# A change to a kernel

A Trainium2 kernel in Tile. Each change is traced through the code before it is run; then its result is given, and at the end why.

## The inputs

From the reference program:

~~~python
D_MODEL = 1024
BATCH = 1
SEQ = 512
DEPTH = 1
CHUNK = 64
QBLK = 128
EPS = 1e-6
REC_HEADS = 4
REC_DK = 128
REC_DV = 128
REC_W = REC_HEADS * REC_DV
ATT_HEADS = 8
ATT_DH = 64
ATT_W = ATT_HEADS * ATT_DH
IDX_HEADS = 8
IDX_DIM = 64
TOPK_MAX = 256
NUM_BUCKETS = 32
MAX_DISTANCE = 128
N_GROUPS = 4
EXPERTS_PER_GROUP = 4
N_EXPERTS = N_GROUPS * EXPERTS_PER_GROUP
TOP_K_EXPERTS = 2
D_EXPERT = 512
MIX_W = REC_W + ATT_W
IN_SIZES = (REC_HEADS * REC_DK,
            REC_HEADS * REC_DK,
            REC_W,
            REC_W,
            ATT_W, ATT_W, ATT_W,
            IDX_HEADS * IDX_DIM,
            IDX_DIM,
            IDX_HEADS)
D_IN = int(sum(IN_SIZES))
IN_OFFSETS = tuple(int(o) for o in np.cumsum(IN_SIZES)[:-1])
kernel_name = 'hymba_hgrn2_dsa_hmoe_block'
_drawn_inputs = setup_inputs
def setup_inputs(seed: int = 0) -> dict:
    key = jax.random.key(seed)
    ks = jax.random.split(key, 24)
    f32 = jnp.float32
    def nrm(k, shape, s):
        return jax.random.normal(k, shape, f32) * s
    D = D_MODEL
    return {
        'x': nrm(ks[0], (BATCH, SEQ, D), 1.0),
        'c': nrm(ks[1], (BATCH, D), 1.0),
        'w_ada': nrm(ks[2], (DEPTH, D, 6 * D), 0.5 * D ** -0.5),
        'b_ada': nrm(ks[3], (DEPTH, 6 * D), 0.02),
        'norm1_g': 1.0 + nrm(ks[4], (DEPTH, D), 0.02),
        'norm2_g': 1.0 + nrm(ks[5], (DEPTH, D), 0.02),
        'w_in': nrm(ks[6], (DEPTH, D, D_IN), D ** -0.5),
        'lb_logits': nrm(ks[7], (DEPTH + 1, REC_HEADS * REC_DK), 0.5),
        'rec_out_g': 1.0 + nrm(ks[8], (DEPTH, REC_W), 0.02),
        'q_norm_g': 1.0 + nrm(ks[9], (DEPTH, ATT_DH), 0.02),
        'k_norm_g': 1.0 + nrm(ks[10], (DEPTH, ATT_DH), 0.02),
        'idx_k_norm_g': 1.0 + nrm(ks[11], (DEPTH, IDX_DIM), 0.02),
        'idx_k_norm_b': nrm(ks[12], (DEPTH, IDX_DIM), 0.02),
        'attn_out_g': 1.0 + nrm(ks[13], (DEPTH, ATT_W), 0.02),
        'rel_bias': nrm(ks[14], (NUM_BUCKETS, ATT_HEADS), 0.5),
        'w_out': nrm(ks[15], (DEPTH, MIX_W, D), MIX_W ** -0.5),
        'w_rg': nrm(ks[16], (DEPTH, D, N_GROUPS), D ** -0.5),
        'b_rg': nrm(ks[17], (DEPTH, N_GROUPS), 0.01),
        'w_re': nrm(ks[18], (DEPTH, D, N_EXPERTS), D ** -0.5),
        'b_re': nrm(ks[19], (DEPTH, N_EXPERTS), 0.01),
        'w1': nrm(ks[20], (DEPTH, N_EXPERTS, D, D_EXPERT), D ** -0.5),
        'w3': nrm(ks[21], (DEPTH, N_EXPERTS, D, D_EXPERT), D ** -0.5),
        'w2': nrm(ks[22], (DEPTH, N_EXPERTS, D_EXPERT, D), D_EXPERT ** -0.5),
    }
def setup_inputs(seed=0):
    import zlib
    import numpy as np
    out = dict(_drawn_inputs(seed))
    spreads = {}
    factors = {'norm1_g': 3.739,
     'norm2_g': 5.973,
     'lb_logits': 6.725,
     'rec_out_g': 8.0,
     'q_norm_g': 8.0,
     'k_norm_g': 8.0,
     'idx_k_norm_g': 5.014,
     'idx_k_norm_b': 5.299,
     'attn_out_g': 8.0,
     'b_rg': 8.0,
     'b_re': 8.0}
    for name, (base, spread) in spreads.items():
        noise = np.random.default_rng([zlib.crc32(name.encode()), seed]).standard_normal(out[name].shape)
        drawn = base * np.exp(spread * noise) if base else spread * noise
        out[name] = __import__('jax').numpy.asarray(drawn.astype(out[name].dtype))
    for name, factor in factors.items():
        out[name] = (out[name] * factor).astype(out[name].dtype)
    return out
~~~

## The kernel

This version passes the check below. Parts that the changes do not touch are left out, as marked.

~~~python
from contextlib import ExitStack
import numpy as np
import concourse.bass as bass
import concourse.tile as tile
from concourse import mybir
from concourse._compat import with_exitstack
F32 = mybir.dt.float32
F32R = mybir.dt.float32r
BF16 = mybir.dt.bfloat16
I32 = mybir.dt.int32
U32 = mybir.dt.uint32
AF = mybir.ActivationFunctionType
OP = mybir.AluOpType
# ... lines 14 to 16 left out
T, D, P = 512, 1024, 128
KT = D // P
# ... lines 19 to 22 left out
WPB = 3
WX = 1
RING = 4
DDB = 6
MWB = 5
EWB = 8
TMP = {"nl": 3, "pt": 4, "sq": 2, "zs": 2}
TMP2 = {"nl": 2, "oh": 3, "sq": 2, "zs": 2}
TAIL = "f0 s0 g0 r0 f1 s1 g1 r1 f2 s2 g2 r2 k0 q0 v0 f3 s3 g3 r3 k1 q1 v1 k2 q2 v2 k3 q3 v3"
CROSS = 200
SAME = 120
WINDOW = 100
RANKS = "split -2 use -2 iq -1 topk 4 unit 1 att 1 hgrn 3 level 4 rows 3 ada 5 load 5 out 6 pz 7 post 0 first 3 norm -3 hx -1"
ADA_LEAD = 3
LATE = 1000
# ... lines 38 to 44 stand in the diff
POST_D = 1,
EITHER_D, EITHER_P = 1100, 2400
LOADS1 = 28
LOADS2 = 34
IK_PIECE, IQ0, RF0, RQ0, RI0, RG0, AQ0, AK0, AV0 = 0, 1, 5, 9, 13, 17, 21, 25, 29
RANK = {_a: int(_b) for _a, _b in zip(RANKS.split()[::2], RANKS.split()[1::2])}
CST = {}
_off = 0
for _n, _w in (("ident", 128), ("tok", 4), ("tokT", 4), ("tri", 128), ("slot", 128), ("bo64", 128), ("sel2", 128), ("hmask", 448)):
    CST[_n] = (_off, _off + _w)
    _off += _w
CST_W, CST_N = CST["tokT"][1], _off
# ... lines 57 to 63 stand in the diff
class Desk:
    def __init__(self):
        self.free = dict.fromkeys(("pe", "act", "dve", "pool", "dma", "port"), 1700.0)
        self.at, self.last = 0.0, None
        self.tasks, self.done, self.taken, self.count = [], {}, {}, 0
    def engine(self, eng, name):
        return Engine(self, eng, name)
    def issue(self, name, cost, port=False):
        start = max(self.free[name], self.at + (CROSS if self.last != name else 0 if name == "pe" else SAME))
        if port:
            start = max(start, self.free["port"])
        self.free[name] = self.at = start + cost
        if port:
            self.free["port"] = self.at
        self.last = name
    def move(self, size=1.0):
        t = self.free["dma"] = max(self.free["dma"], self.at) + 1460 * size
        return t + LATE
    def spawn(self, gen, name, rank):
        self.count += 1
        self.tasks.append(Task(gen, name, RANK[rank], self.at, self.last, self.count))
    def mark(self, name):
        self.done[name] = self.at
    def start(self, s):
        w, t = s.wait, s.ready
        if isinstance(w, tuple):
# ... lines 90 to 93 left out
            return max(t, self.done[kind, i]) if (kind, i) in self.done else None
        if isinstance(w, list):
            for n in w:
                if n not in self.done:
                    return None
                t = max(t, self.done[n])
# ... lines 100 to 107 left out
    def run(self, *names):
        while self.tasks if not names else not all(n in self.done for n in names):
# ... lines 110 to 119 left out
    def step(self, s, t):
        if not isinstance(s.wait, (str, dict)):
            s.ready = t
        self.at, self.last = s.ready, s.last
        try:
            s.wait = s.gen.send(s.pick)
            s.ready, s.last = self.at, self.last
# ... lines 127 to 137 left out
class Engine:
    RATE = {"act": 0.84, "dve": 1.04, "pool": 2.3}
    def __init__(self, desk, eng, name):
        self.desk, self.eng, self.name = desk, eng, name
    def __getattr__(self, op):
# ... lines 143 to 145 left out
        def call(*a, **k):
# ... lines 147 to 154 left out
            if self.name == "pe":
# ... lines 156 to 158 left out
                elif w.dtype == BF16:
                    cost = max(0.4167 * n, 28.0)
                elif o.shape[0] == 32:
# ... lines 162 to 168 left out
                if op in ("max", "activation") or op.startswith("reduce"):
                    n = int(np.prod(a[1].shape[1:])) + 100 * ("accum_out" in k)
                if op.startswith("tensor_scalar") or op in ("memset", "tensor_copy"):
                    src = a[1] if op != "memset" else None
                    if self.name == "pool" or src is None or getattr(src, "space", None) != PSUM:
                        rate *= 0.52
                cost = 60 + n * rate
            self.desk.issue(self.name, cost, port)
# ... lines 177 to 183 stand in the diff
    sp = nc.sync
    act, dve, pool, pe = (desk.engine(e, n) for e, n in (
        (nc.scalar, "act"), (nc.vector, "dve"), (nc.gpsimd, "pool"), (nc.tensor, "pe")))
    ctx.enter_context(tc.manual_schedule())
    cp = ctx.enter_context(tc.tile_pool(name="cp", bufs=1))
    dp = ctx.enter_context(tc.tile_pool(name="dp", bufs=1, space=DRAM))
    wp = ctx.enter_context(tc.tile_pool(name="wp", bufs=WPB))
    ar = ctx.enter_context(tc.tile_pool(name="ar", bufs=1))
    mp = ctx.enter_context(tc.tile_pool(name="mp", bufs=1))
    mixer = ctx.enter_context(ExitStack())
# ... lines 194 to 196 left out
    def ring(name="raw"):
        return ar.tile([P, D], F32, tag="raw", name=name, bufs=RING)
    def bank(shape=None, tag="a"):
        return ps.tile(shape or [P, 512], F32, tag=tag, name=tag, bufs=BANKS[tag])
    def slot_bank(shape=None, tag="a"):
        yield tag, BANKS[tag]
        return bank(shape, tag), desk.take(tag)
    def slot_banks(shape=None, tag="a"):
        while True:
            yield tag, BANKS[tag]
            yield tag, BANKS[tag] - 1
            i = desk.taken.get(tag, 0) - BANKS[tag]
            if i < 0 or (tag, i) in desk.done:
                return [(bank(shape, tag), desk.take(tag)) for _ in range(2)]
# ... lines 211 to 213 left out
    def slot_tmp(tag, name, shape=None, dtype=F32):
        yield tag, area[0][1][tag]
        return tmp(tag, name, shape, dtype), desk.take(tag)
    def slot_work(name, bufs, shape=None):
        yield name, bufs
        return work(name, shape, bufs), desk.take(name)
# ... lines 220 to 222 left out
    act.dma_start(vc, vec)
    act.dma_start(cs, cst[:, 0:CST_W])
# ... lines 225 to 230 left out
    def V(n, j=None):
        a, b = VEC[n]
        return vc[:, a:b] if j is None else vc[:, a + j:a + j + 1]
    ident = C("ident")
    eps = cp.tile([P, 1], F32, name="eps")
    dve.memset(eps, EPS)
    ones = cp.tile([P, P], F32, name="ones")
    dve.memset(ones, 1.0)
# ... lines 239 to 241 left out
    modD = dp.tile([8, 512], F32, name="modD")
# ... lines 243 to 247 left out
    def tmp(tag, name, shape=None, dtype=F32):
        own, bufs = area[0]
        return own.tile(shape or [P, T], dtype, tag=tag, name=name, bufs=bufs[tag])
# ... lines 251 to 253 left out
    pair = [None] * KT
    fresh = lambda kt, name, dtype=F32: place4(f"B{kt}", [P, 2, T], dtype, name)
    def set_mix(kt, v):
        yield "act"
        pair[kt] = fresh(kt, "mix", F32R)
        act.copy(pair[kt][:, 0], v)
        eng = yield from either(0.5)
        eng.tensor_tensor(pair[kt][:, 1], v, pair[kt][:, 0].bitcast(F32), op=OP.subtract)
        mark(("mix", kt))
    cT = cp.tile([P, 8], F32, name="cT")
    act.activation(cT, V("c"), AF.Exp, scale=-1.0)
    dve.tensor_scalar(cT, cT, 1.0, None, op0=OP.add)
    dve.reciprocal(cT, cT)
    dve.tensor_tensor(cT, cT, V("c"), op=OP.mult)
    order = [IK_PIECE] + [IQ0 + j for j in range(4)]
    for s in TAIL.split():
        order.append({"k": AK0, "q": AQ0, "v": AV0, "r": RI0, "f": RF0, "s": RQ0, "g": RG0}[s[0]] + int(s[1]))
    NZ = len(order)
    stream = [w_in[i] for i in order] + [w_out[i] for i in range(8)]
    raws, halves = {}, {}
    def fetch(n):
        if n < len(stream):
            raws[n] = ring()
            sp.dma_start(raws[n], stream[n])
# ... lines 278 to 285 stand in the diff
                rv = raw.rearrange("p (k c) -> p k c", k=2)
# ... lines 287 to 293 stand in the diff
                wl = wp.tile([P, D], F32R, tag="wl", name="wl")
            act.copy(wh, raw)
            eng = yield from either(1.0)
            eng.tensor_tensor(wl, raw, wh.bitcast(F32), op=OP.subtract)
            halves[n] = wh, wl
            mark(("split", n))
            fetch(n + RING)
    g1b = mp.tile([P, D], F32, tag="g1b", name="g1b")
    hx = [None] * KT
    hp = ExitStack()
    hd = hp.enter_context(tc.tile_pool(name="hd", bufs=1))
    cB = hd.tile([P, 8, 32], F32, name="cB")
    dve.tensor_copy(cB, cT[:, :, None].to_broadcast([P, 8, 32]))
    sel4 = hd.tile([P, 1], F32, name="sel4")
    dve.reduce_sum(sel4, ident[:, 0:P:32], axis=AX)
    sc1 = hd.tile([P, KT], F32, name="sc1")
    dve.tensor_scalar(sc1, V("sc1b"), 1.0, None, op0=OP.add)
    gs1 = hd.tile([P, KT], F32, name="gs1")
    sh1 = hd.tile([P, KT], F32, name="sh1")
    xt, chunk = [], {}
    for i in range(4):
        xt.append(hd.tile([P, 2, T], F32, name="xt", bufs=4))
        sp.dma_start(xt[i].rearrange("p a b -> p (a b)"), xT[i])
        desk.done["xt", i] = desk.move()
# ... lines 318 to 321 left out
    def chunk_gen():
        for k in range(KT):
            yield [("chunk", k - 3)] * (k > 2)
            chunk[k] = hd.tile([P, KT, 2 * P], F32, name="chunk", bufs=3)
            sp.dma_start(chunk[k].rearrange("p a b -> p (a b)"), w_ada1[k])
            desk.done["ada1", k] = desk.move(2.0)
            if k < RING:
                fetch(k)
            if k == RING:
                sp.dma_start(relb, rel)
                sp.dma_start(t5s, t5)
                sp.dma_start(ts.rearrange("p a b -> p (a b)"), cst[:, CST["tri"][0]:CST["slot"][1]])
                desk.done["line0"] = desk.move(0.3)
    def square_gen():
        acc = hd.tile([P, T], F32, name="accx")
        for i in range(4):
# ... lines 338 to 342 left out
            for j in range(2):
                if i + j:
                    dve.tensor_tensor(acc, sq[:, 0] if i == 0 else acc, sq[:, j], op=OP.add)
        ms, mb = yield from slot_bank()
        yield "pe"
        pe.matmul(ms, ones, acc, start=True, stop=True)
# ... lines 349 to 352 left out
    def norm1_gen():
        for k in range(KT):
            yield [("ada1", k)]
            bk, mb = yield from slot_bank()
            for j in range(KT):
                yield "pe"
                g = j % 4
                pe.matmul(bk[32 * g:32 * g + 32, 0:256], cB[:, j], chunk[k][:, j], start=j < 4, stop=j > 3)
# ... lines 361 to 363 left out
            act.copy(row.rearrange("p a b -> p (a b)"), bk[:, 0:256])
            yield "pe"
            for i in range(2):
                pe.matmul(bk[:, 256 + i:257 + i], row[:, i], sel4, start=True, stop=True)
            yield "dve"
            dve.tensor_scalar(gs1[:, k:k + 1], bk[:, 256:257], sc1[:, k:k + 1], V("n1g", k), op0=OP.add, op1=OP.mult)
            dve.tensor_scalar(sh1[:, k:k + 1], bk[:, 257:258], V("sh1b", k), None, op0=OP.add)
            mark(mb)
            spawn(hx_gen(k), ("hx", k), "hx")
    def hx_gen(k):
# ... lines 374 to 381 left out
        dve.scalar_tensor_tensor(hx[k][:, 1], v, sh1[:, k:k + 1], hx[k][:, 0].bitcast(F32), op0=OP.add,
                                 op1=OP.subtract)
    def line_gen():
# ... lines 385 to 388 left out
        pool.tensor_scalar_mul(own0, ident, -float(T))
        pool.tensor_tensor(own0, own0, trib, op=OP.add)
        line = hd.tile([8, 640], F32, name="line")
        for c0, c1 in ((0, 512), (512, 640)):
            pl, mb = yield from slot_bank()
# ... lines 394 to 399 left out
    def mm3(o, ah, al, bh, bl, start, stop):
        pe.matmul(o, ah, bh, start=start, stop=False)
        pe.matmul(o, ah, bl, start=False, stop=False)
        pe.matmul(o, al, bh, start=False, stop=stop)
    def mm3_halves(outs, a, ca, b, cb, stop):
        for sa, sb in ((0, 0), (0, 1), (1, 0)):
            for i, o in enumerate(outs):
                r = slice(64 * i, 64 * i + 64)
                pe.matmul(o, a[r, sa, ca], b[r, sb, cb], start=sa + sb == 0, stop=stop and sa == 1)
    def z_gen(ns, tag):
        for n in ns:
            i = order[n]
            yield [("split", n)]
            z, me = yield from slot_bank(tag=tag)
            wh, wl = halves.pop(n)
            for k in range(KT):
                yield [("hx", k)]
                yield "pe"
                kc = slice(k * P, (k + 1) * P)
                mm3(z, wh[:, kc], wl[:, kc], hx[k][:, 0], hx[k][:, 1], k == 0, k == KT - 1)
# ... lines 420 to 428 left out
        desk.free[e] = t
    desk.at, desk.last = 4000, None
# ... lines 431 to 437 left out
    run("line", *[("hx", k) for k in range(KT)])
    hp.close()
    for j in range(4):
        pool.dma_start(lineR[2 * j:2 * j + 2], lineD[2 * j:2 * j + 2, None, :].to_broadcast([2, P, 640]))
# ... lines 442 to 444 left out
    recs = rp.enter_context(tc.tile_pool(name="recs", bufs=1, side="right"))
    area[0] = heads, TMP
    csm = heads.tile([P, 256], F32, name="csm")
    sp.dma_start(csm, cst[:, CST["bo64"][0]:CST["sel2"][1]])
    hmask = recs.tile([P, 448], F32, name="hmask")
    sp.dma_start(hmask, cst[:, CST["hmask"][0]:])
    hmask = hmask.bitcast(U32)
    idm = ident.bitcast(U32)
# ... lines 453 to 455 left out
    dve.tensor_copy(identb, ident)
# ... lines 457 to 464 left out
    def ik_gen(j, z, zn):
        zs, me = yield from slot_tmp("zs", "zs")
        yield "act"
        act.copy(zs, z)
        mark(zn)
        mu, mb = yield from slot_bank()
        yield "pe"
        pe.matmul(mu, on128[0:64], zs[0:64], start=True, stop=True)
        pw, wb = yield from slot_bank([P, 4, P])
        yield "pe"
        for t in range(4):
            pe.transpose(pw[:, t], zs[:, t * P:(t + 1) * P], ident)
        xc, mx = yield from slot_tmp("zs", "xc")
        sq, ms = yield from slot_tmp("sq", "sq")
        yield "dve"
        dve.scalar_tensor_tensor(xc[0:64], mu[0:64], -2.0, zs[0:64], op0=OP.mult, op1=OP.add)
# ... lines 481 to 487 left out
        va, mb = yield from slot_bank()
# ... lines 489 to 495 left out
        dve.tensor_scalar(xc[0:64], xc[0:64], V("ikg")[0:64], V("ikb")[0:64], op0=OP.mult, op1=OP.add)
        mark(ms)
        yield "act"
        for o in (0, 64):
            act.copy(ikT[o:o + 64, 0], xc[0:64])
# ... lines 501 to 503 left out
        mark(mx)
    scores = keys("scores", [P, 1024], F32)
    score = [None, heads.tile([P, 256], F32, name="score1"), scores[:, 0:384], scores[:, 512:1024]]
    def iq_gen(j, z, zn):
        iqT = pair[4 + j] = fresh(4 + j, "iq", F32R)
        yield "act"
        act.copy(iqT[:, 0], z)
# ... lines 511 to 513 left out
        yield ["ik"] + ([("iq", j - 1, 3)] if j else [])
        for b in range(1, 4):
# ... lines 516 to 518 left out
            mm3_halves([pp[:, :n] for pp, _ in banks], iqT, slice(b * P, (b + 1) * P), ikT, slice(0, n), True)
            for i, (pp, me) in enumerate(banks):
                spawn(score_gen(j, b, i, pp, me), ("iq", j, b, i), "iq")
        yield [("iq", j, b, i) for b in range(1, 4) for i in range(2)]
        mark(("iq", j, 3))
    def score_gen(j, b, i, pp, me):
# ... lines 525 to 535 left out
        else:
            dve.scalar_tensor_tensor(score[b], r[:, :n], w, score[b], op0=OP.mult, op1=OP.add)
# ... lines 538 to 551 left out
    lbm = cp.tile([P, 4], F32, name="lbm")
    dve.tensor_tensor(lbm, V("lb0"), V("lb1"), op=OP.max)
    dve.tensor_tensor(lbc[:, 0], V("lb0"), lbm, op=OP.subtract)
    dve.tensor_tensor(lbc[:, 1], V("lb1"), lbm, op=OP.subtract)
    act.activation(lbc, lbc, AF.Exp)
    dve.tensor_tensor(lbm, lbc[:, 0], lbc[:, 1], op=OP.add)
    dve.reciprocal(lbm, lbm)
    dve.tensor_tensor(lbc[:, 0], lbc[:, 0], lbm, op=OP.mult)
# ... lines 560 to 566 stand in the diff
    for a in atn:
        pool.memset(a, 0.0)
    fT, vR = [None] * 4, [None] * 4
    def sigmoid(z):
        s, me = yield from slot_tmp("nl", "sg")
        yield "act"
        act.activation(s, z, AF.Exp, scale=-1.0)
        yield "act"
        act.activation(s, s, AF.Ln, bias=ones[:, 0:1])
# ... lines 576 to 579 left out
    def rf_gen(h, z, zn):
# ... lines 581 to 583 left out
        dve.tensor_scalar(fT[h], s, lbc[:, 1, h:h + 1], lbc[:, 0, h:h + 1], op0=OP.mult, op1=OP.add)
        mark(me)
    def rq_gen(h, z, zn):
        s, me = yield from sigmoid(z)
        pair[h] = fresh(h, "qg")
        dve.tensor_tensor(pair[h][:, 0], z, s, op=OP.mult)
        mark(me)
        mark(zn)
    def rg_gen(h, z, zn):
# ... lines 593 to 595 left out
        dve.scalar_tensor_tensor(pair[h][:, 1], z, V("recg", h), s, op0=OP.mult, op1=OP.mult)
        mark(me)
        mark(zn)
    def value_gen(z, zn, dst, name, need):
        zs, me = yield from slot_tmp("zs", "zs")
        yield "act"
        act.copy(zs, z)
        mark(zn)
        yield need
        pv, mb = yield from slot_bank([P, 4, P])
        yield "pe"
        for t in range(4):
            pe.transpose(pv[:, t], zs[:, t * P:(t + 1) * P], ident)
# ... lines 609 to 611 left out
        act.copy(v, pv)
        mark(mb)
        dst(v)
    def ri_gen(h, z, zn):
        return value_gen(z, zn, lambda v: vR.__setitem__(h, v), "v", [("hgrn", h - 2)] * (h > 1))
    def level_gen(l, k, q, qf, b, an):
        m = 1 << l
        if l == 0:
            lt, rt = k, qf.rearrange("p (s c) -> p s c", s=4)
        else:
            dd, me = yield from slot_work("dd", DDB)
            bv = b.rearrange("p (n c) -> p n c", c=2 * m)
            dv = dd.rearrange("p (n c) -> p n c", c=2 * m)
# ... lines 625 to 627 left out
            eng.tensor_tensor(dv, bv, bv[:, :, m - 1:m].to_broadcast([P, T // (2 * m), 2 * m]), op=OP.subtract)
# ... lines 629 to 634 left out
            lt = dd
            rt = dd.rearrange("p (s n c) -> p s n c", s=4, c=2 * m)[:, :, :, m:]
        pg, mb = yield from slot_bank([P, 4, 64])
# ... lines 638 to 646 left out
        else:
# ... lines 648 to 654 left out
            dve.copy_predicated(ov, mv[:, None].to_broadcast([P, 4, n, m]), gv)
# ... lines 656 to 659 left out
    def hgrn_gen(h):
        yield [(c, h) for c in "fqg"] + [("hgrn", h - 2)] * (h > 1)
        f, q, g = fT[h], pair[h][:, 0], pair[h][:, 1]
# ... lines 663 to 666 left out
        qf = work("qf", [P, T // 2])
        yield "dve"
        dve.tensor_tensor(qf, q[:, 1::2], f[:, 1::2], op=OP.mult)
        k = f
        dve.tensor_scalar(k, f, -1.0, 1.0, op0=OP.mult, op1=OP.add)
        for t in range(4):
            tt = slice(t * P, (t + 1) * P)
            dve.tensor_tensor_scan(b[:, tt], ones, lf[:, tt], 0.0, OP.mult, OP.add)
        mark(ml)
        an = atn[h % 2]
        for l in range(7):
            spawn(level_gen(l, k, q, qf, b, an), ("level", h, l), "level")
        spawn(end_gen(h, k, q, b, an), ("state", h), "hgrn")
        eb = ebs[h] = work("eb")
        yield "act"
        act.activation(eb, b, AF.Exp)
        mark(("eb", h))
        yield [("state", h)]
        S = carry[h]
        yield "dve"
        dve.tensor_tensor(eb[:, P:], q[:, P:], eb[:, P:], op=OP.mult)
# ... lines 688 to 691 left out
        for t in range(4):
            tt = slice(t * P, (t + 1) * P)
# ... lines 694 to 712 left out
    def end_gen(h, k, q, b, an):
        dd, me = yield from slot_work("dd", DDB)
# ... lines 715 to 727 left out
        keT = work("keT", [P, 3, P])
# ... lines 729 to 733 left out
        for t in range(4):
            tt = slice(t * P, (t + 1) * P)
# ... lines 736 to 745 left out
        S = carry[h] = work("S", [P, 3, P])
        yield "dve"
        dve.tensor_copy(S[:, 0], pS[:, 0])
        for t in (1, 2):
            dve.scalar_tensor_tensor(S[:, t], S[:, t - 1], ebs[h][:, t * P + 127:t * P + 128], pS[:, t],
                                     op0=OP.mult, op1=OP.add)
        mark(mb)
    kT, qT, vT = [None] * 4, [None] * 4, [None] * 4
    def qk_gen(j, lst, g, z, zn):
# ... lines 755 to 757 left out
        ms, mb = yield from slot_bank()
# ... lines 759 to 772 left out
        act.copy(lst[j][:, 0], sq)
# ... lines 774 to 778 left out
    def pair_gen(j, b, u, Wb, den, nmx, PT, nls):
# ... lines 780 to 782 left out
        if MASK_P[b]:
            for i, (nl, _) in enumerate(nls):
                yield "pool"
                pool.tensor_tensor(nl[:, :n], adds[i], negm[:, NOFF[b]:NOFF[b] + n], op=OP.add)
# ... lines 787 to 789 left out
        mm3_halves([pl[:, :n] for pl, _ in banks], qT[j], slice(b * P, (b + 1) * P), kT[j], slice(0, n), MASK_P[b])
# ... lines 791 to 793 left out
        for i in range(2):
            spawn(unit_gen(j, b, i, u, den, nmx, PT, *nls[i], *banks[i], adds[i]), ("unit", j, b, i), "unit")
    def unit_gen(j, b, i, u, den, nmx, PT, nl, mn, pl, mb, add):
        n = NB[b]
        yield "dve"
        dve.tensor_tensor_reduce(nl[:, :n], pl[:, :n], add, 1.0, 3e38, OP.add, OP.min, nmx[:, b, i:i + 1])
# ... lines 800 to 807 left out
        mp_ = desk.take("pt")
        pt, mb = yield from slot_bank([P, 4, P])
        yield "pe"
        for kc in range(b + 1):
            pe.transpose(pt[:, kc], nl[:, kc * P:(kc + 1) * P], ident)
        mark(mn)
        eng, cp_ = (act, act.copy) if i else (dve, dve.tensor_copy)
# ... lines 815 to 818 left out
        if i:
            yield [("unit", j, b, 0)]
            yield "pe"
            for kc in range(b + 1):
                for s in range(2):
                    pe.matmul(u[64 * s:64 * s + 64, b * P:(b + 1) * P], vT[j][:, kc, 64 * s:64 * s + 64],
                              PT[b, s][:, kc * P:(kc + 1) * P], start=kc == 0, stop=kc == b)
            mark(PT["mark", b, 0])
            mark(PT["mark", b, 1])
    def attend_gen(j):
# ... lines 829 to 832 left out
        desk.at = desk.move()
# ... lines 834 to 836 left out
        u, mu = yield from slot_bank(tag="u")
        PT = {}
        for b in range(4):
# ... lines 840 to 842 left out
            spawn(pair_gen(j, b, u, Wb, den, nmx, PT, nls), ("pair", j, b), "unit")
        yield [("den", j, b, i) for b in range(4) for i in range(2)]
        pd, mb = yield from slot_bank([P, 4, P])
        yield "pe"
        for b in range(4):
            pe.transpose(pd[0:2, b], den[:, b], ident)
        d2, md = yield from slot_work("d2", 1, [2, T])
# ... lines 850 to 856 left out
        ms, mb = yield from slot_bank()
# ... lines 858 to 862 left out
        act.activation(sq, ms, AF.Ln)
        act.activation(sq, sq, AF.Exp, scale=-0.5)
        mark(mb)
        yield "dve"
        dve.scalar_tensor_tensor(sq, u, V("attg", j), sq, op0=OP.mult, op1=OP.mult)
        mark(mu)
        yield from set_mix(4 + j, sq)
        mark(me)
# ... lines 871 to 894 stand in the diff
                    dve.scalar_tensor_tensor(acc, t, cT[:, k:k + 1], acc, op0=OP.mult, op1=OP.add)
# ... lines 896 to 917 stand in the diff
            pieces += [(w1, e, q) for q in range(4)] + [(w3, e, q) for q in range(4)]
        if e:
            pieces += [(w2, e - 1, q) for q in range(4)]
    NP = len(pieces)
    early = mw = None
    spots = [lambda: early.tile([P, D], F32, tag="w", name="w", bufs=EWB)] * EWB
    spots += [lambda: mw.tile([P, D], F32, tag="w", name="w", bufs=MWB)] * MWB
    spots += [ring] * RING
    spots += [lambda: mp.tile([P, D], F32, tag="g1b", name="w"), lambda: place4("A7", [P, D], F32, "w")]
# ... lines 927 to 930 left out
    held, split_w = {}, {}
    def load(n, eng=sp):
        if n < NP and n not in held:
            src, e, q = pieces[n]
            held[n] = spots[n % NS]()
            eng.dma_start(held[n], src[e][:, q * D:(q + 1) * D])
    def loads(n):
        for i in range(n):
# ... lines 939 to 945 stand in the diff
            load(n)
            desk.at = max(desk.at, desk.move() - 2000)
            yield None
    kinds = [(IK_PIECE, ik_gen, lambda j: "ik", "iq"), (IQ0, iq_gen, lambda j: ("iq", j), "iq"),
             (RF0, rf_gen, lambda j: ("f", j), "use"), (RQ0, rq_gen, lambda j: ("q", j), "use"),
             (RI0, ri_gen, lambda j: ("v_r", j), "use"), (RG0, rg_gen, lambda j: ("g", j), "use"),
             (AQ0, lambda j, *z: qk_gen(j, qT, qgn, *z), lambda j: ("aq", j), "use"),
             (AK0, lambda j, *z: qk_gen(j, kT, V("kg"), *z), lambda j: ("ak", j), "use"),
             (AV0, av_gen, lambda j: ("av", j), "use")]
# ... lines 955 to 962 stand in the diff
    for t in range(4):
        sp.dma_start(xm[t], x[t * P:(t + 1) * P, :])
        desk.done["x", t] = desk.move()
    gs2b, sh2b, g2b = (place4(f"A{4 + i}", [P, D], F32, n) for i, n in enumerate(("gs2b", "sh2b", "g2b")))
    rbb = mp.tile([P, 20], F32, name="rbb")
    wr = mp.tile([P, KT, 20], F32, name="wr")
    L = mp.tile([P, 4, 24], F32, name="L")
    pool.memset(L, LOW)
# ... lines 971 to 973 left out
    pool.dma_start(rbb, bass.AP(tensor=rb.tensor, offset=rb.offset, ap=[[0, P], [1, 20]]))
    pool.dma_start(wr.rearrange("p k c -> p (k c)"), w_r)
    def rows_gen():
        yield ["ada1"]
        mod_rows(gs2b, 4)
        mod_rows(sh2b, 2)
        mod_rows(g2b, 6)
        n2b = place4("A7", [P, D], F32, "n2b")
        sp.dma_start(n2b, bass.AP(tensor=n2g.tensor, offset=n2g.offset, ap=[[0, P], [1, D]]))
        desk.at = desk.move()
        yield "dve"
        dve.scalar_tensor_tensor(gs2b, gs2b, 1.0, n2b, op0=OP.add, op1=OP.mult)
        pc, mo = yield from slot_bank(tag="o")
        for kh in range(2):
            shT, m1 = yield from slot_tmp("zs", "shT")
            gsT, m2 = yield from slot_tmp("zs", "gsT")
            for src, dst in ((sh2b, shT), (gs2b, gsT)):
                pt, mb = yield from slot_bank([P, 4, P])
                yield "pe"
                for k in range(4):
                    pe.transpose(pt[:, k], src[:, (4 * kh + k) * P:(4 * kh + k + 1) * P], ident)
                yield "act"
                act.copy(dst, pt.rearrange("p a b -> p (a b)"))
# ... lines 997 to 1005 left out
            dve.tensor_tensor(w4, w4, gc.to_broadcast([P, 4, 20]), op=OP.mult)
            mark(m2)
        yield "dve"
        dve.tensor_tensor(cb, pc[:, 0:20], rbb, op=OP.add)
        mark(mo)
    h2s, routed, px = [None] * 4, {}, []
    def out_gen():
        nonlocal mw, sel, oh0, pair2
        for half in range(2):
            if half:
                yield [("att", j) for j in range(4)] + ["rows", "early"]
                gp.close()
                mw = ctx.enter_context(tc.tile_pool(name="mw", bufs=1, reuse_waits="tile"))
                area[0] = mw, TMP2
                loads(EWB + MWB)
                for n, w, v in (("g1", 8, -MARK), ("gm", 8, None), ("em", 16, None), ("e8", 8, None),
                                ("e2", 8, -MARK), ("er", 16, None)):
                    routed[n] = mw.tile([P, 4, w], F32, name=n)
                    if v:
                        pool.memset(routed[n], v)
                sel = mw.tile([P, 4, 16], BF16, name="sel")
                oh0 = tmp("sq", "oh0", [P, 4, P])
                pair2 = mw.tile([P, 4, 16, 5], BF16, name="pair")
# ... lines 1029 to 1055 stand in the diff
        yield "dve"
        dve.tensor_tensor(xm[t][:, cc], xm[t][:, cc], o, op=OP.add)
        mark(mz)
    sel = oh0 = pair2 = None
    def post_gen(t):
        yield [("add", 1, 0, t)] + [("post", t - 2)] * (t > 1)
        if t > 1:
            yield [("place", t - 2)]
        h2 = (place4(f"B{t}", [P, D], F32, "h2") if t < 2 else
              mw.tile([P, D], F32, tag=("yo", "xe")[t - 2], name="h2"))
        hT = place4(f"B{2 + t % 2}", [P, KT, P], F32, "hT")
        pr, mr = yield from slot_bank([P, 20], tag="uo"[t % 2])
        for kh in range(2):
            if kh:
                yield [("add", 1, 1, t)]
            cc = slice(512 * kh, 512 * kh + 512)
            spawn(norm_gen(t, kh, h2), ("norm", t, kh), "post")
            pt, mb = yield from slot_bank([P, 4, P])
            yield "pe"
            for k in range(4):
                pe.transpose(pt[:, k], xm[t][:, (kh * 4 + k) * P:(kh * 4 + k + 1) * P], ident)
            if kh:
                mark(("turned", t))
            eng, cp_ = (dve, dve.tensor_copy) if kh in POST_D else (act, act.copy)
# ... lines 1080 to 1083 left out
            for k in range(4 * kh, 4 * kh + 4):
                pe.matmul(pr, hT[:, k], wr[:, k], start=k == 0, stop=k == KT - 1)
# ... lines 1086 to 1090 left out
        dve.scalar_tensor_tensor(L[:, t, 4:], pr, ss2[:, t:t + 1], cb, op0=OP.mult, op1=OP.add)
        mark(mr)
        spawn(store_gen(t, h2), ("store", t), "post")
        r = routed
        for f in (lambda: dve.reduce_max(r["g1"][:, t, 0:1], L[:, t, 4:8], axis=AX),
# ... lines 1096 to 1098 left out
                  lambda: dve.tensor_tensor(r["em"][:, t].rearrange("p (g e) -> p g e", g=4),
                                            L[:, t, 8:].rearrange("p (g e) -> p g e", g=4),
                                            r["gm"][:, t, 4:8, None].to_broadcast([P, 4, 4]), op=OP.add),
# ... lines 1102 to 1107 left out
        p0, mb = yield from slot_bank([P, 1])
# ... lines 1109 to 1116 left out
    def norm_gen(t, kh, h2):
        cc = slice(512 * kh, 512 * kh + 512)
        sc, me = yield from slot_tmp("nl", "sc")
        yield "act"
        act.activation(sc, xm[t][:, cc], AF.Square, accum_out=hsq[:, t, kh:kh + 1])
# ... lines 1122 to 1127 left out
        else:
            yield "dve"
            dve.tensor_scalar(hsq[:, t, 0:1], hsq[:, t, 0:1], 1.0 / D, EPS, op0=OP.mult, op1=OP.add)
    def store_gen(t, h2):
# ... lines 1132 to 1140 left out
        pool.tensor_tensor(h2, h2, sh2b, op=OP.add)
        act.dma_start(h2D[t * P:(t + 1) * P, :], h2)
        act.dma_start(out[t * P:(t + 1) * P, :], xm[t])
    def first_gen():
        yield ["out", ("store", 0), ("sel", 0), ("turned", 3)] + [("add", 1, 1, t) for t in range(4)]
        for _ in range(2):
            t, _m = yield from slot_bank([P, 4, P], "z")
            px.append(t)
            yield "pe"
            pe.matmul(px[-1], onesb, trib[:, 0:1, None].to_broadcast([P, 4, P]), start=True, stop=False)
        for t in range(4):
            yield [("store", t), ("sel", t)] + [("pr", 3)] * (t > 0)
            for k in range(KT):
# ... lines 1154 to 1156 left out
    spawn(rows_gen(), "rows", "rows")
    spawn(out_gen(), "out", "out")
    spawn(first_gen(), "first", "first")
# ... lines 1160 to 1162 left out
    idx = mw.tile([P, 16], I32, name="idx")
    wts = mw.tile([P, 16], F32, name="wts")
    posb = mw.tile([P, 4, 16], BF16, name="posb")
# ... lines 1166 to 1169 left out
    def add_rows(y, ix):
        pool.indirect_dma_start(out=out, out_offset=bass.IndirectOffsetOnAxis(ap=ix, axis=0),
                                in_=y, in_offset=None, bounds_check=T - 1, oob_is_err=False, compute_op=OP.add)
    def gather(e):
        XE[e] = mw.tile([P, D], F32, tag="yo" if e == 1 else "xe", name="xe")
# ... lines 1175 to 1197 left out
    dve.tensor_tensor(comb, comb, w.to_broadcast([P, 4, 16]), op=OP.mult)
# ... lines 1199 to 1210 left out
    def split2(n):
        if n >= NP or n in split_w:
            return
        raw = held[n]
        own = mw if n % (WPB + WX) >= WPB else wp
        wh = own.tile([P, D], F32R, tag="wh", name="wh", bufs=WX if own is mw else WPB)
        wl = own.tile([P, D], F32R, tag="wl", name="wl", bufs=WX if own is mw else WPB)
        act.copy(wh, raw)
        dve.tensor_tensor(wl, raw, wh.bitcast(F32), op=OP.subtract)
# ... lines 1220 to 1250 left out
    def up(e, w, mid=None):
        xh, xl = XT[e]
        o = pq.tile([P, 512], F32, tag=f"h{w}", name="h")
        for n in range(4):
            if n == 2 and mid:
                mid()
            wh, wl = piece()
# ... lines 1258 to 1277 left out
    def down(e, mid=None):
        a, b = HT.pop(e)
        o = [pq.tile([P, 512], F32, tag=f"y{c}", name="y") for c in range(2)]
        for k in range(4):
            wh, wl = piece()
            for c in range(2):
                cc = slice(512 * c, 512 * c + 512)
# ... lines 1285 to 1288 left out
        for c in range(2):
            cc = slice(512 * c, 512 * c + 512)
            dve.scalar_tensor_tensor(y[:, cc], o[c], wts[:, e:e + 1], g2b[:, cc], op0=OP.mult, op1=OP.mult)
        add_rows(y, idx[:, e:e + 1])
    def further():
# ... lines 1294 to 1299 left out
        for c in range(1, 4):
            with tc.For_i(0, 16) as e:
# ... lines 1302 to 1317 left out
                xT = mw.tile([P, KT, P], F32, tag="w", name="xTf", bufs=MWB)
                for kh in range(2):
                    pt = pq.tile([P, 4, P], F32, tag="t", name="pt", bufs=2)
                    for k in range(4):
                        pe.transpose(pt[:, k], xe[:, (kh * 4 + k) * P:(kh * 4 + k + 1) * P], ident)
                    act.copy(xT[:, kh * 4:kh * 4 + 4], pt)
                hs = []
                for src in (w1, w3):
                    o = pq.tile([P, 512], F32, tag=f"h{src is w3:d}", name="h")
                    for n in range(4):
                        raw = mw.tile([P, D], F32, tag="w", name="raw", bufs=MWB)
                        sp.dma_start(raw, src[one].rearrange("e p c -> (e p) c")[:, n * D:(n + 1) * D])
                        for i in range(2):
                            k = 2 * n + i
                            pe.matmul(o, xT[:, k], raw[:, 512 * i:512 * i + 512], start=k == 0, stop=k == KT - 1)
# ... lines 1333 to 1336 left out
                hT = mw.tile([P, 4, P], F32, tag="w", name="hTf", bufs=MWB)
                pt = pq.tile([P, 4, P], F32, tag="t", name="pt", bufs=2)
                for k in range(4):
                    pe.transpose(pt[:, k], s[:, k * P:(k + 1) * P], ident)
                act.copy(hT, pt)
                o = [pq.tile([P, 512], F32, tag=f"y{i}", name="y") for i in range(2)]
                for k in range(4):
                    raw = mw.tile([P, D], F32, tag="w", name="raw", bufs=MWB)
                    sp.dma_start(raw, w2[one].rearrange("e p c -> (e p) c")[:, k * D:(k + 1) * D])
                    for i in range(2):
                        pe.matmul(o[i], hT[:, k], raw[:, 512 * i:512 * i + 512], start=k == 0, stop=k == 3)
                y = mw.tile([P, D], F32, tag="yo", name="yo", bufs=1)
                for i in range(2):
                    cc = slice(512 * i, 512 * i + 512)
                    dve.scalar_tensor_tensor(y[:, cc], o[i], wt, g2b[:, cc], op0=OP.mult, op1=OP.mult)
# ... lines 1352 to 1381 left out
def _constants():
    c = np.zeros((P, CST_N), np.float32)
    def put(n, a):
        o = CST[n][0]
        c[:a.shape[0], o:o + a.shape[1]] = a
    s = np.arange(P)[:, None]
    put("ident", np.eye(P))
    put("bo64", (s // 64 == s.T // 64) / 64.0)
# ... lines 1390 to 1394 left out
    put("hmask", hm.reshape(P, 448))
    put("tri", s < s.T)
    put("sel2", np.arange(2)[:, None] == s.T // 64)
    put("tok", s + P * np.arange(4)[None])
    put("tokT", s + P * np.arange(4)[None] - T)
    put("slot", np.broadcast_to(np.arange(P)[None], (P, P)))
# ... lines 1401 to 1407 left out
    t5 = (np.arange(32)[:, None] == bucket[None]).astype(np.float32)
    return c, t5
def _layout(a):
    f = {}
    f["x"] = a["x"][0]
    f["xT"] = f["x"].T.reshape(4, 2, P, T).transpose(0, 2, 1, 3).reshape(4, P, 2 * T)
    f["w_ada"] = a["w_ada"][0]
    wa = f["w_ada"][:, :2 * D].reshape(KT, P, 2, KT, P)[:, :, ::-1]
    f["w_ada1"] = wa.transpose(3, 1, 0, 2, 4).reshape(KT, P, 2 * D)
    wi = a["w_in"][0]
    def piece(cols):
        return cols.reshape(KT, P, P).transpose(1, 0, 2).reshape(P, KT * P)
    ik = np.concatenate([wi[:, 4096:4168], np.zeros((D, 56), wi.dtype)], axis=1)
    offs = [(3584, 4), (512, 4), (0, 4), (1024, 4), (1536, 4), (2048, 4), (2560, 4), (3072, 4)]
    f["w_in"] = np.stack([piece(ik)] + [piece(wi[:, o + P * j:o + P * j + P]) for o, n in offs for j in range(n)])
    wo = a["w_out"][0].reshape(2, 2, 2, P, 2, 512).transpose(0, 4, 1, 3, 2, 5)
    f["w_out"] = wo.reshape(8, P, D)
    f["w_r"] = np.concatenate([a["w_rg"][0], a["w_re"][0]], axis=1).reshape(KT, P, 20).transpose(1, 0, 2).reshape(P, 160)
    for n, kt, w in (("w1", 8, 512), ("w3", 8, 512), ("w2", 4, 1024)):
        f[n] = a[n][0].reshape(16, kt, P, w).transpose(0, 2, 1, 3).reshape(16, P, kt * w)
    v = np.zeros((P, VEC_W), np.float32)
    def put(n, b):
        v[:, VEC[n][0]:VEC[n][1]] = b.reshape(VEC[n][1] - VEC[n][0], P).T
    ba = a["b_ada"][0].reshape(6, D)
    put("c", a["c"][0])
    put("sh1b", ba[0])
    put("sc1b", ba[1])
    put("n1g", a["norm1_g"][0])
    put("lb0", a["lb_logits"][0])
    put("lb1", a["lb_logits"][1])
    put("recg", a["rec_out_g"][0])
# ... lines 1439 to 1452 stand in the diff
    arrays = _layout({n: np.asarray(a) for n, a in inputs.items()})
    nc = bacc.Bacc("TRN2", target_bir_lowering=False, num_devices=1)
    args = [nc.dram_tensor(f"in_{n}_dram", arrays[n].shape, mybir.dt.from_np(arrays[n].dtype),
                           kind="ExternalInput").ap() for n in _INS]
    out = nc.dram_tensor("out_0_dram", (T, D), F32, kind="ExternalOutput").ap()
    with tile.TileContext(nc) as tc:
        hymba_kernel(tc, *args, out)
    r = run_bass_kernel_spmd(nc, [{f"in_{n}_dram": arrays[n] for n in _INS}], core_ids=[0])
    return r.results[0]["out_0_dram"].reshape(1, T, D)
~~~

## The check

Each version is built for the chip and then run in the instruction-level simulator with its race detector on. The run must end, and the outputs must be finite and agree with the reference within bounds. A version can fail by a data race, a semaphore race, a deadlock, NaN or inf, wrong values, a read of memory that it has not written, or a refusal by the build. The simulator fills memory that was never written with NaN and refuses most reads of bytes that still belong to an earlier tile. Tile gives a tile its slot at its first write; tiles of one tag take their slots in the order in which the code first writes them, while other ready work may be reordered; a deadlock over slots is found when the kernel is built.

## Change 1, to the kernel above

~~~diff
--- before.py
+++ after.py
@@ -38,7 +38,6 @@
 HEAD_TAG = "zzou"
 HEAD = len(HEAD_TAG)
 BANKS = {"a": 4, "z": 2, "o": 1, "u": 1}
-ADA1 = "ik"
 DD_R = 1
 MASK_P = [False, False, True, True]
 H2_D = 0, 1
@@ -57,7 +56,7 @@
 VEC = {}
 _off = 0
 for _n, _w in (("c", 8), ("sc1b", 8), ("sh1b", 8), ("n1g", 8), ("lb0", 4), ("lb1", 4), ("recg", 4),
-               ("qg", 1), ("kg", 1), ("ikg", 1), ("ikb", 1), ("attg", 4)):
+               ("qg", 1), ("kg", 1), ("ikg", 1), ("ikb", 1), ("attg", 4), ("mod", 32)):
     VEC[_n] = (_off, _off + _w)
     _off += _w
 VEC_W = _off
@@ -177,7 +176,7 @@
             return r
         return call
 @with_exitstack
-def hymba_kernel(ctx, tc, x, xT, w_ada1, w_ada, w_in, w_out, w_r, w1, w3, w2, vec, rows, n2g, rb, rel, cst, t5, out):
+def hymba_kernel(ctx, tc, x, xT, w_ada1, w_ada, w_in, w_out, w_r, w1, w3, w2, vec, n2g, rb, rel, cst, t5, out):
     nc = tc.nc
     desk = Desk()
     spawn, mark, run = desk.spawn, desk.mark, desk.run
@@ -278,8 +277,9 @@
             desk.done["raw", n] = desk.move()
     def split_gen():
         for n in range(len(stream)):
-            yield ([("raw", n)] + [("used", n - (WPB if n >= HEAD + WPB else HEAD))] * (n >= HEAD)
-                   + ["ada0"] * (n >= NZ))
+            late = n - NZ - 4
+            yield ([("raw", n)] + [("used", NZ + 1 + late // 2 if late >= 0 else n - (WPB if n >= HEAD + WPB else HEAD))]
+                   * (n >= HEAD) + ["ada0"] * (n >= NZ))
             raw = raws.pop(n)
             if n >= NZ:
                 eng = yield from either(1.0)
@@ -287,7 +287,10 @@
                 c = (n - NZ) // 2 % 2
                 eng.tensor_tensor(rv, rv, g1b[:, None, c * 512:c * 512 + 512].to_broadcast([P, 2, 512]), op=OP.mult)
             yield "act"
-            if WPB <= n < HEAD:
+            if late >= 0:
+                wh = wp.tile([P, D], F32R, tag=("wh", "wl")[late % 2], name="wh")
+                wl = wp.tile([P, D], F32R, tag="wl", name="wl")
+            elif WPB <= n < HEAD:
                 wh, wl = (place4(f"B{2 * (n - WPB) + i}", [P, D], F32R, "wB") for i in range(2))
             else:
                 wh = wp.tile([P, D], F32R, tag="wh", name="wh")
@@ -560,7 +563,7 @@
     dve.tensor_scalar(lbc[:, 1], lbc[:, 0], -1.0, 1.0, op0=OP.mult, op1=OP.add)
     qgn = cp.tile([P, 1], F32, name="qgn")
     dve.tensor_scalar(qgn, V("qg"), -0.125, None, op0=OP.mult)
-    RIGHT = ("dd", "acc0", "acc1")[:3 * DD_R] + ("f", "b", "eb", "qf", "keT", "S", "v", "atn0", "atn1")
+    RIGHT = ("dd", "acc")[:2 * DD_R] + ("f", "b", "eb", "qf", "keT", "S", "v", "atn0", "atn1")
     def work(name, shape=None, bufs=2):
         return (recs if name in RIGHT else heads).tile(shape or [P, T], F32, tag=name, name=name, bufs=bufs)
     atn = [work(f"atn{i}", [P, 4, P], 1) for i in range(2)]
@@ -871,24 +874,23 @@
     def mod_rows(dst, r):
         pool.dma_start(dst, bass.AP(tensor=modD.tensor, offset=modD.offset + r * 512, ap=[[0, P], [1, D]]))
         return desk.move()
-    def ada_gen(i, parts, after):
-        yield after
+    def ada_gen():
+        yield ["ik"]
         loaded = []
         def load_gen():
-            for n in range(4 * KT):
+            for n in range(8 * KT):
                 g, k = divmod(n, KT)
-                yield [("ada", i, n - ADA_LEAD)] * (n >= ADA_LEAD)
+                yield [("ada", n - ADA_LEAD)] * (n >= ADA_LEAD)
                 t, me = yield from slot_work("dd", DDB)
-                c = parts[g // 2] * D + g % 2 * 512
-                sp.dma_start(t, w_ada[k * P:(k + 1) * P, c:c + 512])
+                sp.dma_start(t, w_ada[k * P:(k + 1) * P, 2 * D + g * 512:2 * D + g * 512 + 512])
                 loaded.append((t, me))
-                desk.done["adaw", i, n] = desk.move(0.5)
-        spawn(load_gen(), ("adal", i), "ada")
-        for g in range(4):
-            acc, ma = yield from slot_work(f"acc{i}", 1)
+                desk.done["adaw", n] = desk.move(0.5)
+        spawn(load_gen(), "adal", "ada")
+        for g in range(8):
+            acc, ma = yield from slot_work("acc", 2)
             for k in range(KT):
                 n = g * KT + k
-                yield [("adaw", i, n)]
+                yield [("adaw", n)]
                 t, me = loaded[n]
                 yield "dve"
                 if k:
@@ -896,22 +898,25 @@
                 else:
                     dve.tensor_scalar(acc, t, cT[:, 0:1], None, op0=OP.mult)
                 mark(me)
-                mark(("ada", i, n))
+                mark(("ada", n))
             bk, mb = yield from slot_bank([P, P])
             yield "pe"
             for q in range(4):
-                pe.matmul(bk[32 * q:32 * q + 32], ones[:, 0:32], acc[:, q * P:(q + 1) * P], start=True, stop=True)
-            quarters = lambda r: r[4 * i + g:4 * i + g + 1, :].rearrange("a (q c) -> (a q) c", q=4)
-            pool.dma_start(acc[0:P:32, P:2 * P], quarters(rows))
-            desk.at += 2500
-            yield "dve"
-            dve.tensor_tensor(acc[:, 0:P], bk, acc[:, P:2 * P], op=OP.add)
+                r = slice(32 * q, 32 * q + 32)
+                pe.matmul(bk[r], ones[:, 0:32], acc[:, q * P:(q + 1) * P], start=True, stop=False)
+                pe.matmul(bk[r], V("mod", 4 * g + q).to_broadcast([P, 32]), ident, start=False, stop=True)
+            yield "act"
+            act.copy(acc[:, 0:P], bk)
             mark(mb)
-            pool.dma_start(quarters(modD), acc[0:P:32, 0:P])
+            pool.dma_start(modD[g:g + 1, :].rearrange("a (q c) -> (a q) c", q=4), acc[0:P:32, 0:P])
             mark(ma)
-        if i == 0:
-            desk.at += 2500
-            desk.at = mod_rows(g1b, 0)
+            if g == 1:
+                spawn(g1_gen(), "ada0", "ada")
+        desk.at += 2500
+    def g1_gen():
+        yield None
+        desk.at += 2500
+        desk.at = mod_rows(g1b, 0)
     pieces = []
     for e in range(17):
         if e < 16:
@@ -939,7 +944,7 @@
             load(i)
     def early_gen():
         nonlocal early
-        yield [("hgrn", 3)] + ["ada0", "ada1"] * DD_R
+        yield [("hgrn", 3), "ada0"] + ["ada1"] * DD_R
         rp.close()
         early = ctx.enter_context(tc.tile_pool(name="early", bufs=1, side="right", reuse_waits="tile"))
         for n in range(EWB):
@@ -955,8 +960,7 @@
     spawn(z_gen(range(HEAD, NZ), "z"), "z", "pz")
     for b in (1, 2, 3):
         spawn(topk_gen(b), ("topk", b), "topk")
-    spawn(ada_gen(0, (2, 3), ["ik"]), "ada0", "ada")
-    spawn(ada_gen(1, (4, 5), [ADA1]), "ada1", "ada")
+    spawn(ada_gen(), "ada1", "ada")
     spawn(early_gen(), "early", "load")
     run("z")
     xm = [place4(f"A{t}", [P, D], F32, "xm") for t in range(4)]
@@ -1029,27 +1033,26 @@
                 pool.tensor_copy(pair2[:, :, :, 0], C("tok")[:, 0:1, None].to_broadcast([P, 4, 16]))
                 pool.tensor_tensor(pair2[:, :, :, 1], C("tokT")[:, :, None].to_broadcast([P, 4, 16]),
                                    C("tok")[:, 0:1, None].to_broadcast([P, 4, 16]), op=OP.subtract)
-            for c in range(2):
-                cc = slice(c * 512, (c + 1) * 512)
+            for a, b in ((a, b) for a in range(4) for b in range(2)):
+                c, t = (b, a) if half else (a // 2, a % 2 * 2 + b)
+                tt = slice(t * P, (t + 1) * P)
                 n = NZ + half * 4 + c * 2
-                for t in range(4):
-                    tt = slice(t * P, (t + 1) * P)
-                    if half and c:
-                        spawn(post_gen(t), ("post", t), "post")
-                    o, mz = yield from slot_bank(tag="z")
-                    for p in range(2):
-                        yield [("split", n + p)]
-                        wh, wl = halves[n + p]
-                        for k in range(2):
-                            kt = 4 * half + 2 * p + k
-                            yield [("mix", kt)]
-                            mx = pair[kt]
-                            kc = slice(k * 512, k * 512 + 512)
-                            yield "pe"
-                            mm3(o, mx[:, 0, tt], mx[:, 1, tt], wh[:, kc], wl[:, kc], p + k == 0, p + k == 2)
-                        if t == 3:
-                            mark(("used", n + p))
-                    spawn(add_gen(half, c, t, o, mz), ("add", half, c, t), "use")
+                if half and c:
+                    spawn(post_gen(t), ("post", t), "post")
+                o, mz = yield from slot_bank(tag="z")
+                for p in range(2):
+                    yield [("split", n + p)]
+                    wh, wl = halves[n + p]
+                    for k in range(2):
+                        kt = 4 * half + 2 * p + k
+                        yield [("mix", kt)]
+                        mx = pair[kt]
+                        kc = slice(k * 512, k * 512 + 512)
+                        yield "pe"
+                        mm3(o, mx[:, 0, tt], mx[:, 1, tt], wh[:, kc], wl[:, kc], p + k == 0, p + k == 2)
+                    if t == 3:
+                        mark(("used", n + p))
+                spawn(add_gen(half, c, t, o, mz), ("add", half, c, t), "use")
     def add_gen(half, c, t, o, mz):
         cc = slice(c * 512, (c + 1) * 512)
         yield [("x", t)] + [("add", 0, c, t)] * half
@@ -1439,14 +1442,14 @@
     for n, s in (("qg", "q_norm_g"), ("kg", "k_norm_g"), ("ikg", "idx_k_norm_g"), ("ikb", "idx_k_norm_b")):
         put(n, np.concatenate([a[s][0], a[s][0]]))
     put("attg", a["attn_out_g"][0])
+    put("mod", ba[2:6])
     f["vec"] = v
-    f["rows"] = ba[2:6].reshape(8, 512)
     f["n2g"] = a["norm2_g"]
     f["rb"] = np.concatenate([a["b_rg"], a["b_re"]], axis=1)
     f["rel"] = a["rel_bias"]
     f["cst"], f["t5"] = _constants()
     return {n: np.ascontiguousarray(b) for n, b in f.items()}
-_INS = ["x", "xT", "w_ada1", "w_ada", "w_in", "w_out", "w_r", "w1", "w3", "w2", "vec", "rows", "n2g", "rb", "rel", "cst", "t5"]
+_INS = ["x", "xT", "w_ada1", "w_ada", "w_in", "w_out", "w_r", "w1", "w3", "w2", "vec", "n2g", "rb", "rel", "cst", "t5"]
 def kernel(**inputs):
     import concourse.bacc as bacc
     from concourse.bass_utils import run_bass_kernel_spmd
~~~

### Trace

1. Hunks in diff order.
 - `ADA1` is dropped.
 - `VEC` gains `("mod", 32)`, so `vc` grows by 32 fp32 columns (128 bytes a partition).
 - The signature and `_INS` lose `rows`.
 - `split_gen` gets a new wait for the last four `w_out` pieces, and the `wh` tiles of every second one of them take tag `wl` in pool `wp` (`WPB = 3`).
 - `RIGHT` has `"acc"` in place of `"acc0", "acc1"`.
 - The two `ada_gen` tasks become one with 8 groups, bias added on TensorE, an ACT evacuation, and `g1_gen` named `"ada0"`.
 - `early_gen` names `"ada0"` always.
 - `out_gen` walks (c, t) in a new order for the second half.
 - `_layout` puts `ba[2:6]` into `vec`.

2. Arguments. The new signature reads `..., w2, vec, n2g, rb, rel, cst, t5, out`, and `_INS` ends `"w2", "vec", "n2g", "rb", "rel", "cst", "t5"`. The order agrees. The one printed use of `ADA1` was the removed spawn.

3. Bias layout. `put("mod", ba[2:6])` does `b.reshape(32, P).T`, so column m holds flat elements 128m to 128m+127 of the four parts. Group g, quarter q covers flat 512g + 128q, which is column 4g + q, and the code reads `V("mod", 4 * g + q)`. First: g=0, q=0 gives column 0. Last: g=7, q=3 gives column 31. `vec` is loaded into `vc` at the start by `act.dma_start(vc, vec)`, so the bytes are written.

4. The bias matmul. Stationary is the [128,1] column broadcast to [128,32], moving is `ident` [128,128], output 32 rows by 128. With `lhsT.T @ rhs`, each output row is the bias column laid along the free axis, as wanted. Does the step-0 stationary operand break a rule? Its partition dimension steps one row and the repeated dimension is a later element step, which is the operand form the Trainium skill describes for SBUF operands; both operands are fp32. The skill does not speak of a step of 0 on a stationary operand in particular, so a small doubt remains.

5. Accumulation in `bk`. Quarter q writes partitions 32q to 32q+31, one quadrant. The Trainium skill's PSUM page has `first_mm` clear bits per bank and written quadrant, so quarter 1's `start=True` cannot clear quarter 0's bits. Each pair start/stop is consecutive. The sum is right. `act.copy(acc[:, 0:P], bk)` overwrites columns the matmuls have read, an order Tile tracks; all 128 rows of `bk` are written.

6. The loads and rows. The old column was `parts[g//2]*D + g%2*512`; the new one is `2*D + g*512`, giving 2D for g=0, 4D for g=4 and 5D+512 for g=7. `modD[g]` then holds gate1 in 0 and 1, shift2 in 2 and 3, scale2 in 4 and 5, gate2 in 6 and 7. Reads: `mod_rows(g1b, 0)`, `(gs2b, 4)`, `(sh2b, 2)`, `(g2b, 6)`. They agree. `g1_gen` is spawned after group 1's store was issued, so the read follows both writes in program order.

7. Slots of `acc`. Two single tiles become one tag with 2 slots; the space is equal. Group 2 takes group 0's slot after `mark(ma)`, in the same task. The dd loader waits `("ada", n - ADA_LEAD)`, three back; n=3 waits ("ada", 0), and n=63 waits ("ada", 60). All are marked in turn. `early_gen` waits `"ada1"`, the whole task, before `rp.close()`. This part closes.

8. Piece numbers. `order` has 1 + 4 + 28 = 33 entries, so `NZ = 33`, and `stream` has 41. `late = n - NZ - 4`: pieces 37, 38, 39, 40 have late 0, 1, 2, 3. Waits: 37 and 38 on ("used", 34), 39 and 40 on ("used", 35).

9. New order in `out_gen`. Half 0: `c, t = (a // 2, a % 2 * 2 + b)` gives c0 t0..t3, then c1 t0..t3, as before. It marks used 33 and 34 at c0 t3, used 35 and 36 at c1 t3. Half 1: `c, t = (b, a)` gives t0c0, t0c1, t1c0, t1c1, ..., t3c0, t3c1. With `n = NZ + half * 4 + c * 2`, c0 reads 37 and 38, c1 reads 39 and 40. All four pieces are thus live from t0 to t3, each with a `wh` and a `wl` read by `mm3`: eight [P, D] tiles.

10. Do eight tiles fit in `wp`? The late branch:
 `wh = wp.tile([P, D], F32R, tag=("wh", "wl")[late % 2], name="wh")`
 `wl = wp.tile([P, D], F32R, tag="wl", name="wl")`
 Tag `wh`: 37h, 39h. Tag `wl`: 37l, 38h, 38l, 39l, 40h, 40l. Tag `wl` has 3 slots, no `bufs` being given, so it must hold six tiles that are all live at once.

11. Tracing the `wl` ring. Before the late pieces, the last three are 34l, 35l, 36l.
 - 37l takes 34l's slot, free after half 0 c0 t3.
 - 38h takes 35l's and 38l takes 36l's, free after half 0 c1 t3. These c1 matmuls need splits 35 and 36, which come earlier in `split_gen`, so this wait can end.
 - 39l takes 37l's slot. The last reader of 37l is half 1, t3c0.
 - 40h and 40l take the slots of 38h and 38l, also free only after t3c0.

12. Does the desk's wait save it? Piece 39 waits only on ("used", 35), marked at half 0 c1 t3, so the write of 39l is issued before half 1 reaches t3. Had it waited for 37's use, `yield [("split", n + p)]` at t0c1 would have stalled the desk instead. Either way it does not help.

13. The cycle. The second matmul of `mm3` at half 1, t0c1 reads 39l. 39l's first write, `eng.tensor_tensor(wl, raw, ...)`, needs 37l's slot. 37l is released after t3c0's matmul. MATMULs run in program order on TensorE (Trainium skill, TensorE page), and t3c0 stands after t0c1. So t0c1 waits on 39l, 39l on t3c0, and t3c0 on t0c1. No schedule breaks it, for `out_gen` issues TensorE's work in this order and `tc.manual_schedule()` keeps each engine to the written order.

14. Could an omitted line widen the tag? `wp` is opened with `bufs=WPB` and `WPB = 3`, and both `wl` requests in the late branch are printed. `raw` is not used as the second tile: the subtract writes `wl`. The wait `NZ + 1 + late // 2` matches one new tile per piece (37h after 34's `wh`, 38h after 34's `wl`), a count that the extra `wl` tile exceeds.

15. Remaining place: `post_gen(t)` is spawned at t, c1 before the bank is taken, and waits `("add", 1, 0, t)`, spawned one iteration earlier. That closes.

16. Weighing. The adaLN merge is sound as far as printed, with only the broadcast stationary operand in doubt. The `wl` tag needs six live tiles in three slots, and the slot wait closes a cycle through TensorE's order on every schedule. The forecast is a deadlock over slots, found when the kernel is built.

Verdict before the run: it deadlocks (chance of passing: 4 in 100).

### Result

The version deadlocked.

~~~text
DeadlockException: Deadlock detected!
Tile dd_3496 (needed by I-3497, InstDMACopy from kernel.py::885) is waiting for a slot of tag 'dd' (without tag= or offset=, a tile's tag is its name) of pool 'recs' (bufs=6); all of that tag's slots are held by dd_3292, dd_3329, dd_3419, dd_3469, dd_3484, dd_3488.
Tile wl_3448 (needed by I-3452, InstTensorTensor from kernel.py::146) is waiting for a slot of tag 'wl' (without tag= or offset=, a tile's tag is its name) of pool 'wp' (bufs=3); all of that tag's slots are held by wh_3402, wl_3356, wl_3403.
If the tiles on a line above must be live at the same time, raise bufs= for their tag or give some of them another tag.
  line 1461, in kernel: with tile.TileContext(nc) as tc:
~~~

## Trying a fix

Steps 10 to 13 found it. `wl_3448` is 39l; the holders `wl_3356`, `wh_3402` and `wl_3403` are 37l, 38h and 38l, live until half 1's t3c0. The `dd` line likely follows from the blocked subtract. Eight tiles need two places beyond `wp`'s six.

~~~diff
--- before.py
+++ after.py
@@ -278,6 +278,6 @@
     def split_gen():
         for n in range(len(stream)):
-            late = n - NZ - 4
-            yield ([("raw", n)] + [("used", NZ + 1 + late // 2 if late >= 0 else n - (WPB if n >= HEAD + WPB else HEAD))]
+            last = n == NZ + 7
+            yield ([("raw", n)] + ["mw" if last else ("used", n - (WPB if n >= HEAD + WPB else HEAD))]
                    * (n >= HEAD) + ["ada0"] * (n >= NZ))
             raw = raws.pop(n)
@@ -288,7 +288,7 @@
                 eng.tensor_tensor(rv, rv, g1b[:, None, c * 512:c * 512 + 512].to_broadcast([P, 2, 512]), op=OP.mult)
             yield "act"
-            if late >= 0:
-                wh = wp.tile([P, D], F32R, tag=("wh", "wl")[late % 2], name="wh")
-                wl = wp.tile([P, D], F32R, tag="wl", name="wl")
+            if last:
+                wh = mw.tile([P, D], F32R, tag="wh", name="wh", bufs=WX)
+                wl = mw.tile([P, D], F32R, tag="wl", name="wl", bufs=WX)
             elif WPB <= n < HEAD:
                 wh, wl = (place4(f"B{2 * (n - WPB) + i}", [P, D], F32R, "wB") for i in range(2))
@@ -1022,4 +1022,5 @@
                 mw = ctx.enter_context(tc.tile_pool(name="mw", bufs=1, reuse_waits="tile"))
                 area[0] = mw, TMP2
+                mark("mw")
                 loads(EWB + MWB)
                 for n, w, v in (("g1", 8, -MARK), ("gm", 8, None), ("em", 16, None), ("e8", 8, None),
~~~

Pieces 37, 38 and 39 take the slots of 34, 35 and 36 in both tags of `wp`, all freed in half 0. Piece 40 takes the `wh` and `wl` slots that `mw` already keeps for `split2`, so no space is added. It waits for `mw`, which opens before t0c1 needs it. Remaining risks are an ordering in left-out lines, and the new bias matmul or `acc` ring, whose values no run has yet checked. Chance of passing: 80 in 100.

The patched version passed the check.

The run confirms that the order in which the build found a deadlock now completes, with values within bounds; the patched version was not run on a chip. The patch cures the fault. It keeps the new order and the merged adaLN work. It gives up splitting piece 40 before `mw` opens, and pieces 38 and 39 now wait for the use of 35 and 36, each one piece later than in change 1. The patch changes no `dd` line and that deadlock is gone too, which fits a `dd` wait that followed from the subtract. The exact path stays inferred, since the body of `either` is not printed.

## Why change 1 failed

The deciding rule is that a slot is freed only after its tile's last reader, while under `tc.manual_schedule()`, which this kernel enters, each engine keeps its instructions in the written order. With the engine's order fixed so, a slot whose last reader stands behind a reader of the tile that waits for it is never freed, unless another slot of the tag comes free for that tile. The rest comes from the printed tile requests.

Before the change half 1 ran c outermost, so it used two pieces at a time, four tiles. Each piece took one `wh` and one `wl` slot, after the wait on the piece three back.

On a chip. The build stops while the instructions are being ordered, so no program exists and nothing reaches a chip.

The trace in hindsight. The forecast was right, by the right cause. Steps 10 to 13 decided it, and they hold. Step 14 guesses at an intent behind the wait `NZ + 1 + late // 2`; the verdict does not rest on it. Step 7 tested the `dd` loader's desk waits alone and did not ask whether a stalled subtract could hold the `dd` slots, the message's first `Tile` line. Step 4's doubt about the broadcast stationary operand is settled for the check: the patched version keeps that matmul and passes.

To carry over. When a loop order is changed so that more weight pieces are used in turn, count the tiles live at once under each tag, both halves of every piece, against its slots, and ask whether a slot's last reader stands behind a reader of the tile that waits for it.
